# A change to a kernel

A Trainium2 kernel in raw Bass. Each change is traced through the code before it is run; then its result is given, and at the end why.

## The inputs

From the reference program:

~~~python
D_MODEL = 1024
BATCH = 1
SEQ = 512
DEPTH = 2
CHUNK = 64
RMS_EPS = 1e-6
S5_WIDTH = 512
S5_GROUP_CH = 16
S5_GROUPS = S5_WIDTH // S5_GROUP_CH
S5_STATE = 64
ML_HEADS = 4
ML_HEAD_DIM = 128
ML_WIDTH = ML_HEADS * ML_HEAD_DIM
ML_CONV = 4
AB_IN = S5_WIDTH + 3 * ML_WIDTH
AB_OUT = S5_WIDTH + ML_WIDTH
SWA_Q_HEADS = 16
SWA_KV_HEADS = 2
SWA_GROUP = SWA_Q_HEADS // SWA_KV_HEADS
SWA_HEAD_DIM = 64
SWA_WINDOW = 128
SWA_WIN_CHUNKS = SWA_WINDOW // CHUNK
SWA_QKV = (SWA_Q_HEADS + 2 * SWA_KV_HEADS) * SWA_HEAD_DIM
N_REL_BUCKETS = 32
REL_MAX_DIST = 128
D_FF = 2816
FFN_CONV = 3
N_EVEN = (DEPTH + 1) // 2
N_ODD = DEPTH // 2
kernel_name = 'hybrid_s5_mlstm_swa_convffn'
~~~

The reference program's inputs, by name, type and shape:

~~~text
x: float32 [1, 512, 1024]
rel_bias: float32 [32, 16]
norm_mix_g: float32 [2, 1024]
norm_ffn_g: float32 [2, 1024]
norm_final_g: float32 [1024]
ffn_w_up: float32 [2, 1024, 5632]
ffn_conv_w: float32 [2, 3, 2816]
ffn_conv_b: float32 [2, 2816]
ffn_w_down: float32 [2, 2816, 1024]
ab_w_in: float32 [1, 1024, 2048]
s5_log_dt: float32 [1, 32]
s5_a_re: float32 [1, 32, 64]
s5_a_im: float32 [1, 32, 64]
s5_b_re: float32 [1, 32, 64, 16]
s5_b_im: float32 [1, 32, 64, 16]
s5_c_re: float32 [1, 32, 16, 64]
s5_c_im: float32 [1, 32, 16, 64]
s5_d: float32 [1, 512]
s5_w_glu: float32 [1, 512, 512]
ml_conv_w: float32 [1, 4, 512]
ml_conv_b: float32 [1, 512]
ml_w_q: float32 [1, 4, 128, 128]
ml_w_k: float32 [1, 4, 128, 128]
ml_w_gates: float32 [1, 1536, 8]
ml_b_gates: float32 [1, 8]
ml_norm_g: float32 [1, 512]
ab_w_out: float32 [1, 1024, 1024]
swa_w_qkv: float32 [1, 1024, 1280]
swa_b_qkv: float32 [1, 1280]
swa_sinks: float32 [1, 16]
swa_w_o: float32 [1, 1024, 1024]
~~~

## The kernel

This version passes the check below. Parts that the changes do not touch are left out, as marked.

~~~python
from contextlib import ExitStack
import numpy as np
import concourse.bass as bass
from concourse import mybir
P = 128
SEQ = 512
DM = 1024
KB = DM // P
D_FF = 2816
FJ = D_FF // P
HEADS = 4
SB = SEQ // P
GROUPS, GCH, STATE = 32, 16, 64
PAIRS = GROUPS // 2
CH = P // GCH
NCH = SEQ // CH
SUP = 8
HALF_CH = NCH // 2
QH, AHD, WIN = 16, 64, 64
NC = SEQ // WIN
KW = 2 * WIN + 1
EPS = 1e-6
NUM_BANK = (6, 0, 6, 0)
Y_BANK = (4, 6)
EXPM_LOG = 10
T_IN, T_QK = 0, 12
T_O = 13
T_GLU = 17
T_YB = 19
T_YA = 21
T_OUT = 23
T_UP = [27, 113]
T_DN = [T_UP[0] + 2 * FJ, T_UP[1] + 2 * FJ]
T_QKV = T_DN[0] + 3 * KB
NQKV = 10
T_WO = T_QKV + NQKV
T_END = T_DN[1] + 3 * KB
assert T_WO + KB == T_UP[1] and T_END % 2 == 1
O_IN, O_O, O_GLU, O_OUT = 0, 12, 16, 20
O_UP = [28, 98]
O_DN = [O_UP[0] + 2 * FJ, O_UP[1] + 2 * FJ]
O_QKV = O_DN[0] + KB
O_WO = O_QKV + NQKV
assert O_WO + KB == O_UP[1]
RAWS, RING = 2, 4
IN_BANK = (0, 1, 2, 3, 4, 5, 6, 0, 1, 2, 3, 0, 1, 2, 3, 0)
QK_BANK = (1, 2, 3, 0)
E_WIDTH = tuple(SEQ - P * s for s in range(SB))
E_AT = tuple(sum(E_WIDTH[:s]) for s in range(SB))
COLS = {}
def _col(name, n):
    COLS[name] = (sum(w for _, w in COLS.values()), n)
# ... lines 53 to 57 left out
NCOL = sum(w for _, w in COLS.values())
NFIRST = KB + 3 * PAIRS
OUT_TILES = [T_YA, T_YA, T_YA + 1, T_YA + 1] + [T_OUT + k for k in range(4)]
OUT_SPLITS = [None, T_YA + RING, None, T_YA + 1 + RING] + [T_OUT + k + RING for k in range(4)]
WO_TILES = [T_WO + m for m in range(KB)]
WO_SPLITS = [T_WO + m + RING for m in range(KB)]
ITEMS = 2 * KB
WO_FIRST = {14: ((0, 0), (1, 0), (2, 0), (0, 1), (1, 1)), 15: ((2, 1), (3, 0), (3, 1), (0, 2), (1, 2)),
            16: ((2, 2), (3, 2), (0, 3), (1, 3), (2, 3)), 17: ((3, 3), (0, 4), (1, 4), (2, 4), (3, 4)),
            18: ((0, 5), (1, 5), (2, 5), (3, 5))}
def used_count(t):
    return t + 1 if t < T_QK else t if t < T_GLU else t - 2
class Steps:
    def __init__(self, sem):
        self.sem, self.n, self.i, self.per = sem, 0, None, 0
    def up(self, ins):
        ins.then_inc(self.sem, 1)
        self.n += 1
    def value(self):
        return self.n if self.i is None else self.i * self.per + self.n
    def enter(self, i, per):
        self.i, self.per, self.base = i, per, self.n
    def leave(self, iters):
        assert self.n - self.base == self.per, (self.n - self.base, self.per)
        self.i, self.n = None, self.base + self.per * iters
def build(nc, wstream, xT, params, bc, consts, band, outT, u_scratch):
    f32, f32r = mybir.dt.float32, mybir.dt.float32r
    ACT, ALU, AX = mybir.ActivationFunctionType, mybir.AluOpType, mybir.AxisListType
    ctx = ExitStack()
    def sem(name):
        return ctx.enter_context(nc.semaphore(name))
    top = [nc.sbuf_base + (-nc.sbuf_base) % 64]
    def at(name, shape, offset, dt=f32):
        return nc.alloc_sbuf_tensor_at(name, shape, dt, offset=offset)
    def size(shape):
        return (int(np.prod(shape[1:])) * 4 + 63) // 64 * 64
    def sb(name, shape, dt=f32):
        o = top[0]
        top[0] += size(shape)
        return at(name, shape, o, dt)
    raw = sb("raw", [P, RAWS, 8 * P])
    whi = sb("whi", [P, RING, 8 * P], f32r)
    wlo = sb("wlo", [P, RING, 8 * P], f32r)
    xn_at = top[0]
# ... lines 102 to 116 left out
    def col(name, j=0, parts=P):
        o = COLS[name][0] + j
        return prm[0:parts, o:o + 1]
    def cols(name, parts=P):
        o, n = COLS[name]
        return prm[0:parts, o:o + n]
    base = top[0]
    end = nc.sbuf_usable_end
    def plan(*items, start=base):
        o, out = start, []
        for name, shape, dt in items:
            out.append(at(name, shape, o, dt))
            o += size(shape)
        assert o <= end, (items[0][0], o - end)
        return out
# ... lines 132 to 157 left out
    vT = at("vT", [P, HEADS, SEQ], v_at)
    hb = at("hb", [P, 2, SEQ], v_at)
    otok = at("otok", [P, 2, SB, P], v_at + 4096)
    vtok = at("vtok", [P, HEADS, SB, P + 1], xc_at)
    past_v = xc_at + size([P, HEADS, SB, P + 1])
    yaf = at("yaf", [P, 4, SEQ], xc_at)
    lfs = at("lf", [32 + HEADS, SEQ], past_v)
    f_rows = slice(32, 32 + HEADS)
    lf = lfs[f_rows, :]
    arow = at("arow", [HEADS, SEQ], xc_at + 8192 + 4096)
    fcum = at("fcum", [HEADS, SEQ], xc_at + 8192 + 6144)
    wbuf = at("wbuf", [P, 2, SEQ], past_v)
    cdiag = at("cdiag", [P, 2, PAIRS, 2, GCH], sigo_at + 4096)
    nm = at("nm", [32 + HEADS, SEQ], ssum_at - 4096, f32r)
    g8 = at("g8", [104, SEQ], ssum_at)
    tail = sigo_at + 8192 + size([P, 2, PAIRS, NCH]) + 2048
    bcp, xpad, cacc, xcf, ptmp, sm, qq, acol, turn, floor, hsm, selr = plan(
        ("bcp", [P, 4, PAIRS * GCH], f32), ("xpad", [P, 3 + SEQ], f32), ("cacc", [P, SEQ], f32),
        ("xcf", [P, SEQ], f32), ("ptmp", [P, 4, 256], f32), ("sm", [P, 40, PAIRS], f32),
        ("qq", [P, 2, SUP, 2 * PAIRS], f32), ("acol", [P, SB, HEADS], f32),
        ("turn", [P, 2, PAIRS, HALF_CH], f32), ("floor", [P, SB, HEADS], f32), ("hsm", [P, 2, 3, SB], f32), ("selr", [P, HEADS], f32r), start=tail)
    pt_at = tail + 4096 + 2112 + 2 * 2048
    ebuf = at("ebuf", [P, sum(E_WIDTH)], tail + 4096)
    tprod = at("tprod", [P, 2, PAIRS, HALF_CH], gg_at)
    uprod = at("uprod", [P, 2, PAIRS, HALF_CH], gg_at + 4096)
    xr = at("xr", [P, 2, 2, PAIRS, HALF_CH], gg_at + 8192)
    kt = at("kt", [P, SEQ], tail + 4096)
    dmask = at("dmask", [P, SEQ], pt_at)
    skipb = at("skipb", [GCH, SEQ], ssum_at - 2048)
    rtmp = at("rtmp", [P, 2, 2, PAIRS, GCH], tail + 4096 + 2112)
    fre, fim = ff[:, 0, :, :], ff[:, 1, :, :]
    gre, gim = gg[:, 0, :, :], gg[:, 1, :, :]
    (aq, akd, avT, vwin, bandsb, sbuf2, pbuf, ptb, ohi, olo, st) = plan(
        ("aq", [P, 8, SEQ], f32), ("akd", [P, 2, WIN + SEQ], f32), ("avT", [P, WIN + SEQ], f32),
        ("vwin", [P, NC, P], f32), ("bandsb", [P, QH, P], f32), ("sbuf2", [P, 2, 4, KW], f32),
        ("pbuf", [P, 4, 4, KW], f32), ("ptb", [P, 2, SEQ], f32), ("ohi", [P, 8, SEQ], f32r),
        ("olo", [P, 8, SEQ], f32r), ("st", [P, 4, 3, 4], f32))
    assert base + 5 * 16384 + 4096 <= h_at
    outb = at("outb", [P, KB, SEQ], xn_at)
    bank = [ctx.enter_context(nc.psum_tensor(f"bank{b}", [P, SEQ], f32)) for b in range(8)]
    raw_in = [sem(f"raw_in{s}") for s in range(RAWS)]
    half_in = [sem(f"half_in{t}") for t in range(RING)]
    gain_in, half_hi, half_lo = sem("gain_in"), sem("half_hi"), sem("half_lo")
    hi_done, lo_done = sem("hi_done"), sem("lo_done")
    tile_used = sem("tile_used")
    out_freed = sem("out_freed")
    params_in, con_in, bc_in, band_in = sem("params_in"), sem("con_in"), sem("bc_in"), sem("band_in")
    x_in = [sem(f"x_in{k}") for k in range(KB)]
    consts_set = sem("consts_set")
    pads_set = sem("pads_set")
    sq_done, acc_done = sem("sq_done"), sem("acc_done")
    mean_done, rstd_done, rms_done = sem("mean_done"), sem("rstd_done"), sem("rms_done")
    xhi_done, xlo_done = sem("xhi_done"), sem("xlo_done")
    dve_step, act_step, pool_step = sem("dve_step"), sem("act_step"), sem("pool_step")
    conv_done, silu_done, a_done, ahi_done, alo_done = (sem(n) for n in (
        "conv_done", "silu_done", "a_done", "ahi_done", "alo_done"))
    u_saved, u_back = sem("u_saved"), sem("u_back")
    s5_recip, prep_done = sem("s5_recip"), sem("prep_done")
    ybhi_done, ohi_done, olo_done = sem("ybhi_done"), sem("ohi_done"), sem("olo_done")
    yahi_done = sem("yahi_done")
    mconv_done, xcf_done, xchi_done, xclo_done = (sem(n) for n in ("mconv_done", "xcf_done", "xchi_done", "xclo_done"))
    o_scaled, sigo_done = sem("o_scaled"), sem("sigo_done")
    dt_done, g_built, lam_sq = sem("dt_done"), sem("g_built"), sem("lam_sq")
    k_ready, k_copied, k_final, toep_clear, toep_built = (sem(n) for n in (
        "k_ready", "k_copied", "k_final", "toep_clear", "toep_built"))
    m1_ready, m1_copied = sem("m1_ready"), sem("m1_copied")
    s5in_ready, s5in_copied, scan_done = sem("s5in_ready"), sem("s5in_copied"), sem("scan_done")
    qk_ready, gates_ready, gates_copied, fsel_ready = (sem(n) for n in (
        "qk_ready", "gates_ready", "gates_copied", "fsel_ready"))
    absf_done, expf_done, lnf_done, rows_done, sum_rows, floor_cols = (sem(n) for n in (
        "absf_done", "expf_done", "lnf_done", "rows_done", "sum_rows", "floor_cols"))
    acol_ready, acol_copied, vtok_ready, vtok_copied = (sem(n) for n in (
        "acol_ready", "acol_copied", "vtok_ready", "vtok_copied"))
    nmb_ready, floor_set, e_done, sc_ready, w_done, w_used = (sem(n) for n in (
        "nmb_ready", "floor_set", "e_done", "sc_ready", "w_done", "w_used"))
    hsq_done, dsq_done, head_gated, floored, o_turned, hms_added, hfac_done, yb_done = (sem(n) for n in (
        "hsq_done", "dsq_done", "head_gated", "floored", "o_turned", "hms_added", "hfac_done", "yb_done"))
    y_ready, y_copied, yt_ready, gelu_done = (sem(n) for n in (
        "y_ready", "y_copied", "yt_ready", "gelu_done"))
    gahi_done, galo_done, glu_ready, glusig_done, ya_done = (sem(n) for n in (
        "gahi_done", "galo_done", "glu_ready", "glusig_done", "ya_done"))
    x_back, cdiag_set = sem("x_back"), sem("cdiag_set")
    g0_done, g_mid, q_done, q_evac, k_evac, f_done = (sem(n) for n in (
        "g0_done", "g_mid", "q_done", "q_evac", "k_evac", "f_done"))
    kt_copied, kt_ready = sem("kt_copied"), sem("kt_ready")
# ... lines 243 to 258 left out
    HALF = [slice(0, SEQ // 2), slice(SEQ // 2, SEQ)]
    x_free = sem("x_free")
    def tokens(hd, k):
        return bank[NUM_BANK[hd] + k][:, 0:2 * (P + 1)].rearrange("p (t v) -> p t v", v=P + 1)
    last_bank = (bank[(O_DN[1] + KB - 1) % 4], bank[4])
    block = ctx.enter_context(nc.Block())
    def wait_tile_used(eng, t):
        if isinstance(t, tuple):
            eng.wait_ge(tile_used, t[1] * t[2] + used_count(t[0]))
        elif t == T_QK:
            eng.wait_ge(qk_ready, 8)
        elif t in (T_GLU, T_GLU + 1):
            eng.wait_ge(glu_ready, 2 * (t - T_GLU + 1))
        else:
            eng.wait_ge(tile_used, used_count(t))
    @block.sync
    def _(sp):
        pairs_of = wstream[0:T_END - 1].rearrange("(r s) p f -> r s p f", s=RAWS)
        sp.dma_start(prm[:, 0:NFIRST], params[:, 0:NFIRST]).then_inc(gain_in, 16)
        for k in range(KB):
            sp.dma_start(xin[:, k, :], xT[:, k, :]).then_inc(x_in[k], 16)
            if k < 4:
                part = slice(512 * (k % 2), 512 * (k % 2) + 512)
                sp.dma_start(raw[:, k // 2, part], wstream[k // 2][:, part]).then_inc(
                    raw_in[k // 2] if k % 2 else half_in[k // 2], 16)
            if k == 4:
                sp.dma_start(prm[:, NFIRST:NCOL], params[:, NFIRST:NCOL]).then_inc(params_in, 16)
        for t in (2, 3):
            for k in range(2):
# ... lines 288 to 290 left out
                else:
                    sp.wait_ge(half_lo, t - 1)
                sp.dma_start(raw[:, t % RAWS, part], wstream[t][:, part]).then_inc(
                    raw_in[t % RAWS] if k else half_in[t], 16)
        sp.dma_start(con[:, :, :], consts).then_inc(con_in, 16)
        def load(t, s, need):
            sp.wait_ge(lo_done, need)
            sp.dma_start(raw[:, s, :], wstream[t]).then_inc(raw_in[s], 16)
        def loads(t0, t1):
            with sp.Fori(t0 // 2, t1 // 2) as r:
                need0, need1 = sp.snap(r * 2 - 1), sp.snap(r * 2)
                sp.wait_ge(lo_done, need0)
                sp.dma_start(raw[:, 0, :], pairs_of[r, 0]).then_inc(raw_in[0], 16)
                sp.wait_ge(lo_done, need1)
                sp.dma_start(raw[:, 1, :], pairs_of[r, 1]).then_inc(raw_in[1], 16)
        sp.dma_start(bcp[:, :, :], bc).then_inc(bc_in, 16)
        for t in range(4, 9):
            load(t, t % RAWS, t - 1)
        sp.wait_ge(out_freed, 4)
        sp.dma_start(u_scratch.rearrange("m p s c -> p m (s c)"), uperm[:, :, :]).then_inc(u_saved, 16)
# ... lines 311 to 313 left out
        def gather(s):
            src = u_scratch.rearrange("m (g i) s c -> i (m g) s c", i=GCH)[:, :, CH - 1 - s, :]
            sp.dma_start(uc[s * GCH:(s + 1) * GCH, :, :], src).then_inc(u_back, 16)
        for t in range(11, 15):
            gather(t - 11)
            load(t, t % RAWS, t - 1)
        load(15, 1, 14)
        for s in range(4, CH):
            gather(s)
        for t in range(16, 21):
            load(t, t % RAWS, t - 1)
        sp.wait_ge(k_final, 1)
        for ts, free, need in (((5, 4), toep_mid, 1), ((7, 6), toep_clear, 1), ((3, 2, 1, 0), toep_clear, 2)):
# ... lines 327 to 351 left out
    def _(pool):
        steps = Steps(pool_step)
        G = nc.gpsimd
        def do(ins):
            steps.up(ins)
        def settle():
            pool.wait_ge(pool_step, steps.value())
# ... lines 359 to 364 left out
        def sum_squares(first):
            for m in range(KB):
                add_square(KB * first + m, m)
        def add_square(n, m):
            pool.wait_ge(sq_done, n + 1)
            if m == 0:
                pool.wait_ge(mean_done, n // KB)
                G.tensor_copy(ssum[:, :], sq[:, m % 2, :]).then_inc(acc_done, 1)
            else:
                pool.wait_ge(acc_done, n)
                G.tensor_tensor(ssum[:, :], ssum[:, :], sq[:, m % 2, :], ALU.add).then_inc(acc_done, 1)
        pool.wait_ge(gain_in, 16)
        lr, den, dt = sm[:, 0, :], sm[:, 26, :], sm[:, 39, :]
        li, ni = cols("aim"), sm[:, 1, :]
# ... lines 379 to 381 left out
        def tt(o, a, b, op):
            do(G.tensor_tensor(o, a, b, op))
        def ts(o, a, s1, op0, s2=None, op1=ALU.bypass):
            if s2 is None:
                do(G.tensor_scalar(o, a, s1, None, op0))
            else:
                do(G.tensor_scalar(o, a, s1, s2, op0, op1))
        def both(ap):
            return ap.unsqueeze(1).to_broadcast([P, 2] + list(ap.shape)[1:])
        def product(a, b0, b1, t=Tt, u=Uu):
            tt(t, a, both(b0), ALU.mult)
            tt(u, a, both(b1), ALU.mult)
            settle()
# ... lines 395 to 442 left out
        BB = bcp[:, 0:2, :].rearrange("p r (a b) -> p r a b", b=GCH)
        def wide(ap):
            return ap.unsqueeze(1).unsqueeze(3).to_broadcast([P, 2, PAIRS, GCH])
        def g_step(s, src, br, bi, last=None):
            tt(T5, src, wide(br), ALU.mult)
            tt(U5, src, wide(bi), ALU.mult)
            settle()
            tt(gg[:, 0, :, s * GCH:(s + 1) * GCH], T5[:, 0], U5[:, 1], ALU.subtract)
            ins = G.tensor_tensor(gg[:, 1, :, s * GCH:(s + 1) * GCH], T5[:, 1], U5[:, 0], ALU.add)
            steps.up(ins) if last is None else ins.then_inc(last, 1)
            if last is None:
                settle()
# ... lines 455 to 502 left out
        CC = bcp[:, 2:4, :].rearrange("p r (a b) -> p r a b", b=GCH)
# ... lines 504 to 521 left out
        def turned_by(dst, src, back, after_sum=0):
            tt(tprod[:, :, :, :], src, turn[:, 0:1, :, :].to_broadcast([P, 2, PAIRS, HALF_CH]), ALU.mult)
            if after_sum:
                pool.wait_ge(hms_added, after_sum)
            tt(uprod[:, :, :, :], src, turn[:, 1:2, :, :].to_broadcast([P, 2, PAIRS, HALF_CH]), ALU.mult)
            settle()
            tt(dst[:, 0], tprod[:, 0], uprod[:, 1], ALU.add if back else ALU.subtract)
            return G.tensor_tensor(dst[:, 1], tprod[:, 1], uprod[:, 0], ALU.subtract if back else ALU.add)
        part = [xs[:, :, :, HALF_CH * b:HALF_CH * (b + 1)] for b in range(2)]
# ... lines 531 to 568 left out
    def _(act):
        steps = Steps(act_step)
        A = nc.scalar.activation
        def split_hi(t, i=0, per=0):
            act.wait_ge(raw_in[t % RAWS], i * (8 * per) + 16 * (t // RAWS + 1))
            if t >= RING:
                wait_tile_used(act, (t - RING, i, per) if per else t - RING)
            A(whi[:, t % RING, :], raw[:, t % RAWS, :], ACT.Copy).then_inc(hi_done, 1)
        def square(src, n, slot, i=0, per=0):
            if n >= 2:
                act.wait_ge(acc_done, i * per + n - 1)
            A(sq[:, slot, :], src, ACT.Square).then_inc(sq_done, 1)
        def last_factor():
            act.wait_ge(out_freed, O_DN[1])
            for hf in range(2):
                act.wait_ge(half_added, hf + 1)
                if hf == 0:
                    act.wait_ge(acc_done, 5 * KB - 2)
                A(sq[:, (KB - 1) % 2, HALF[hf]], h[:, KB - 1, HALF[hf]], ACT.Square).then_inc(half_squared, 1)
                if hf == 0:
                    act.preload_act_table_set("natural_log_exp_and_others")
                act.wait_ge(half_mean, hf + 1)
                A(rstd[:, HALF[hf]], bank[7 - hf][:, HALF[hf]], ACT.Ln, bias=prm[:, NCOL:NCOL + 1]).then_inc(half_log, 1)
                act.wait_ge(half_log, hf + 1)
                A(rstd[:, HALF[hf]], rstd[:, HALF[hf]], ACT.Exp, scale=-0.5).then_inc(half_factor, 1)
        def row_sum_hi(n):
            act.wait_ge(acc_done, KB * (n + 1))
            A(sum_hi[:, :], ssum[:, :], ACT.Copy).then_inc(sum_high, 1)
        def row_factor(n):
            if n:
                row_sum_hi(n)
            act.preload_act_table_set("natural_log_exp_and_others")
            act.wait_ge(mean_done, n + 1)
            if n:
                act.wait_ge(out_freed, (0, O_GLU, O_DN[0], O_WO)[n])
            A(rstd[:, :], bank[7][:, :], ACT.Ln, bias=prm[:, NCOL:NCOL + 1]).then_inc(rms_done, 1)
            act.wait_ge(rms_done, n + 1)
            A(rstd[:, :], rstd[:, :], ACT.Exp, scale=-0.5).then_inc(rstd_done, 1)
        act.wait_ge(consts_set, 1)
        act.preload_act_table_set("natural_log_exp_and_others")
        act.wait_ge(gain_in, 16)
        A(sm[:, 39, :], cols("ldt"), ACT.Exp).then_inc(dt_done, 1)
        for k in range(KB):
            act.wait_ge(x_in[k], 16)
            A(xhi[:, k, :], xin[:, k, :], ACT.Copy, scale=col("g_mix0", k)).then_inc(xhi_done, 1)
            t, part = k // 2, slice(512 * (k % 2), 512 * (k % 2) + 512)
            act.wait_ge(raw_in[t % RAWS] if k % 2 else half_in[t], 16 * (t // RAWS + 1) if k % 2 else 16)
            A(whi[:, t, part], raw[:, t % RAWS, part], ACT.Copy).then_inc(hi_done if k % 2 else half_hi, 1)
        for m in range(KB):
            square(xin[:, m, :], m, m % 2)
        row_sum_hi(0)
        split_hi(RING)
        row_factor(0)
        act.wait_ge(bc_in, 16)
        A(bcp[:, 3, :], bcp[:, 3, :], ACT.Copy, scale=-1.0).then_inc(c_negated, 1)
        for t in range(1, 10):
            split_hi(t + RING)
            if 5 <= t < 9:
                m = t - 5
                act.wait_ge(mconv_done, m + 1)
                if m:
                    act.wait_ge(xclo_done, m)
                A(xcf[:, :], bank[7][:, :], ACT.Silu).then_inc(xcf_done, 1)
                act.wait_ge(xcf_done, m + 1)
                A(xchi[:, m, :], xcf[:, :], ACT.Copy).then_inc(xchi_done, 1)
        act.wait_ge(c_negated, 1)
        act.wait_ge(pads_set, 1)
        for f in range(2):
            r = slice(STATE * f, STATE * f + STATE)
            A(cdiag[r, :, :, f, :], bcp[r, 2:4, :].rearrange("p r (j i) -> p r j i", i=GCH),
              ACT.Copy).then_inc(cdiag_set, 1)
        split_hi(T_QK + 2)
        for hd in range(HEADS):
            act.wait_ge(qk_ready, hd + 1)
            A(qT[:, hd, :], bank[QK_BANK[hd]][:, :], ACT.Copy).then_inc(q_evac, 1)
        split_hi(T_QK + 3)
        for hd in range(HEADS):
            act.wait_ge(qk_ready, HEADS + hd + 1)
            A(kT[:, hd, :], bank[QK_BANK[hd]][:, :], ACT.Copy).then_inc(k_evac, 1)
        split_hi(T_QK + RING)
        for b in range(8):
            act.wait_ge(m1_ready, b + 1)
            dst = (m1re if b < 4 else m1im)[:, 4 * (b % 4):4 * (b % 4) + 4, :]
            A(dst, bank[4 + b % 4][:, :].rearrange("p (j q) -> p j q", q=P), ACT.Copy).then_inc(m1_copied, 1)
        act.wait_ge(k_ready, 1)
        A(kt[:, :], bank[3][:, :], ACT.Copy).then_inc(kt_copied, 1)
        for r in range(2):
            act.wait_ge(s5in_ready, r + 1)
            for k in range(2):
                ins = A(xs[:, r, 8 * k:8 * k + 8, 1:NCH],
                        bank[4 + 2 * r + k][:, :].rearrange("p (j c) -> p j c", c=NCH)[:, :, 0:NCH - 1], ACT.Copy)
            ins.then_inc(s5in_copied, 1)
        for hd in range(HEADS):
            act.wait_ge(vtok_ready, hd + 1)
            if hd == HEADS - 1:
                A(vtok[:, :, :, P:P + 1], ones[:, 0:HEADS * SB].rearrange("p (h s o) -> p h s o", s=SB, o=1), ACT.Copy)
            A(vtok[:, hd, :, 0:P], bank[4 + hd][:, :].rearrange("p (s v) -> p s v", v=P),
              ACT.Copy).then_inc(vtok_copied, 1)
        act.preload_act_table_set("natural_log_exp_and_others")
        act.wait_ge(fsel_ready, 1)
        A(lf, bank[0][f_rows, :], ACT.Abs).then_inc(absf_done, 1)
        A(selr[0:32 + HEADS, :], cols("selg", 32 + HEADS)[:, 0:HEADS], ACT.Copy).then_inc(sel_set, 1)
        act.wait_ge(absf_done, 1)
        A(lf, lf, ACT.Exp, scale=-1.0).then_inc(expf_done, 1)
        act.wait_ge(expf_done, 1)
        A(lf, lf, ACT.Ln, bias=1.0).then_inc(lnf_done, 1)
        act.wait_ge(min_done, 1)
        act.wait_ge(radius_done, 1)
        radius = bank[1][:, :].rearrange("p (j c) -> p j c", c=HALF_CH)
        A(radius[:, :, 0:1], ones[:, 0:1].unsqueeze(2).to_broadcast([P, PAIRS, 1]), ACT.Copy, scale=0.0)
        A(radius[:, :, 1:], sm[:, 23, :].unsqueeze(2).to_broadcast([P, PAIRS, HALF_CH - 1]),
          ACT.Copy).then_inc(radius_set, 1)
        split_hi(T_O + RING)
        split_hi(T_O + 1 + RING)
        def decay(hd, s):
            act.wait_ge(nmb_ready, hd + 1)
            act.wait_ge(masked, hd + 1)
            if hd:
                act.wait_ge(w_done, SB * (hd - 1) + s + 1)
            ins = A(ebuf[:, E_AT[s]:E_AT[s] + P], dmask[:, P * s:P * s + P], ACT.Exp, bias=acol[:, s, hd:hd + 1])
            if s < SB - 1:
                ins = A(ebuf[:, E_AT[s] + P:E_AT[s] + E_WIDTH[s]], bank[2][:, P * (s + 1):], ACT.Exp,
                        bias=acol[:, s, hd:hd + 1])
            ins.then_inc(e_done, 1)
        def head_squares(hd):
            act.wait_ge(w_used, SB * (hd + 1))
            for k in range(2):
                ins = A(hsm[:, hd % 2, 0, 2 * k:2 * k + 2], tokens(hd, k)[:, :, P], ACT.Square, scale=EPS ** 0.5)
            ins.then_inc(dsq_done, 1)
            if hd >= 2:
                act.wait_ge(o_turned, hd - 1)
            for t in range(SB):
                ins = A(otok[:, hd % 2, t, :], tokens(hd, t // 2)[:, t % 2, 0:P], ACT.Square, scale=float(P) ** -0.5,
                        accum_out=hsm[:, hd % 2, 1, t:t + 1])
            ins.then_inc(hsq_done, 1)
        def head_factor(hd):
            act.wait_ge(hms_added, hd + 1)
            steps.up(A(hsm[:, hd % 2, 2, :], hsm[:, hd % 2, 2, :], ACT.Ln))
            act.wait_ge(act_step, steps.value())
            A(hsm[:, hd % 2, 2, :], hsm[:, hd % 2, 2, :], ACT.Exp, scale=-0.5).then_inc(hfac_done, 1)
        def head_hi(hd):
            act.wait_ge(head_gated, hd + 1)
            A(xhi[:, 4 + hd, :], hb[:, hd % 2, :], ACT.Copy).then_inc(ybhi_done, 1)
        def s5_output(q):
            act.wait_ge(y_ready, q + 1)
            for f in range(2):
                first = 4 * (q % 2) + 2 * f
                A(ysb[:, q // 2, :, first:first + 2, :].rearrange("p t j i -> p j t i"),
                  bank[Y_BANK[q % 2] + f][:, 0:2 * P].rearrange("p (j t i) -> p j t i", t=CH, i=GCH),
                  ACT.Copy).then_inc(y_copied, 1)
        def s5_gelu(half):
            for k in range(2):
                act.wait_ge(yt_ready, 2 * half + k + 1)
                A(ga[:, 2 * half:2 * half + 2, :].rearrange("p f (c t) -> p f c t", t=CH)[:, :, :, 4 * k:4 * k + 4],
                  bank[2 + k][:, :].rearrange("p (t f c) -> p f c t", f=2, c=NCH),
                  ACT.Gelu_apprx_tanh).then_inc(gelu_done, 1)
            act.wait_ge(gelu_done, 2 * half + 2)
            for m in (2 * half, 2 * half + 1):
                A(xhi[:, m, :], ga[:, m, :], ACT.Copy).then_inc(gahi_done, 1)
        act.wait_ge(acol_copied, 1)
        for s in range(SB):
# ... lines 730 to 737 left out
        for hd in range(HEADS):
# ... lines 739 to 744 left out
            if hd == 0:
                act.wait_ge(scan_done, 1)
                A(toep[:, 4:6, :, :], ones[:, 0:GCH].unsqueeze(1).unsqueeze(1).to_broadcast([P, 2, GROUPS, GCH]), ACT.Copy,
                  scale=0.0).then_inc(toep_mid, 1)
            if hd >= 2:
# ... lines 750 to 764 left out
        def gate(m):
            act.wait_ge(glu_ready, m + 1)
            A(gsig[:, m, :], bank[4 + m][:, :], ACT.Sigmoid).then_inc(glusig_done, 1)
        def gated_hi(m):
            act.wait_ge(out_freed, O_GLU + m + 1)
            A(xhi[:, m, :], yaf[:, m, :], ACT.Copy).then_inc(yahi_done, 1)
        gate(0)
        gate(1)
# ... lines 773 to 779 left out
        def fresh_hi(g, m):
            A(xhi[:, m, :], h[:, m, :], ACT.Copy, scale=col(g, m)).then_inc(xhi_done, 1)
        def freed_hi(g, b):
            act.wait_ge(x_free, b + 1)
            fresh_hi(g, b)
        def mixed_squares(splits, o0, n, g):
            for m in range(KB - 1):
                if splits[m]:
                    split_hi(splits[m])
                act.wait_ge(out_freed, o0 + m + 1)
                square(h[:, m, :], KB * n + m, m % 2)
            for b in range(KB - 1):
                freed_hi(g, b)
            act.wait_ge(out_freed, o0 + KB)
            fresh_hi(g, KB - 1)
            square(h[:, KB - 1, :], KB * n + KB - 1, (KB - 1) % 2)
            split_hi(splits[KB - 1])
        def attended_squares(splits, o0, n, g):
            for m in range(KB):
                if m < KB - 1:
                    split_hi(splits[m])
                act.wait_ge(out_freed, o0 + m + 1)
                fresh_hi(g, m)
                square(h[:, m, :], KB * n + m, m % 2)
            split_hi(splits[KB - 1])
        def mlp(l):
            t0, d0 = T_UP[l], T_DN[l]
            with act.Fori(0, FJ // 2) as i:
                for jj in range(2):
# ... lines 809 to 813 left out
                    act.wait_ge(a_done, i * 2 + (j + 1))
                    A(ahi[:, i * 2 + jj, :], abuf[:, :], ACT.Copy).then_inc(ahi_done, 1)
            n = 1 + 2 * l + 1
            def down(i, last):
                for s in range(12):
# ... lines 819 to 822 left out
                    if ends:
                        act.wait_ge(out_freed, i * 4 + (O_DN[l] + m + 1))
                        square(h[:, i * 4 + m, :], KB * n + m, m % 2, i, 4)
                        if l == 0:
                            o = COLS["g_mix1"][0] + m
                            A(xhi[:, i * 4 + m, :], h[:, i * 4 + m, :], ACT.Copy,
                              scale=prm[:, bass.ds(i * 4 + o, 1)]).then_inc(xhi_done, 1)
                        if not (last and s >= 8):
# ... lines 831 to 841 left out
        def item_exp(w):
            act.wait_ge(asc_done, w + 1)
            if w >= 4:
                act.wait_ge(apt_ready, w - 3)
            for j in range(4):
                ins = A(pbuf[:, w % 4, j, :], sbuf2[:, w % 2, j, :], ACT.Exp, bias=st[:, w % 4, 0, j:j + 1],
                        accum_out=st[:, w % 4, 1, j:j + 1])
            ins.then_inc(aexp_done, 1)
        def item_probs(v):
            act.wait_ge(apt_ready, v + 1)
            if v >= 2:
                act.wait_ge(ao_ready, v - 1)
            A(ptb[:, v % 2, :], bank[6][:, :], ACT.Copy).then_inc(apt_copied, 1)
        def item_hi(v):
            act.wait_ge(ao_ready, v + 1)
            A(ohi[:, v // 2, 256 * (v % 2):256 * (v % 2) + 256], bank[7][:, 0:256], ACT.Copy).then_inc(ohi_done, 1)
        for m in range(3):
            split_hi(T_QKV + m + RING)
            if m == 1:
                for b in range(2):
                    act.wait_ge(vwin_ready, b + 1)
                    A(vwin[:, 4 * b:4 * b + 4, :], bank[4 + b][:, :].rearrange("p (c v) -> p c v", v=P),
                      ACT.Copy).then_inc(vwin_copied, 1)
        for s in range(ITEMS + 3):
            if 2 <= s < ITEMS + 2:
                item_probs(s - 2)
            if s >= 3:
                item_hi(s - 3)
            if s < ITEMS:
                item_exp(s)
            if s % 2 and s < 14:
                split_hi(T_QKV + 3 + s // 2 + RING)
        attended_squares(WO_SPLITS, O_WO, 3, "g_ffn1")
        row_factor(3)
        mlp(1)
        last_factor()
    @block.vector
    def _(dve):
        steps = Steps(dve_step)
        V = nc.vector
        def settle():
            dve.wait_ge(dve_step, steps.value())
        def split_lo(t, i=0, per=0):
            dve.wait_ge(hi_done, i * per + (t + 1))
            V.tensor_tensor(wlo[:, t % RING, :], raw[:, t % RAWS, :], whi[:, t % RING, :].bitcast(f32),
                            ALU.subtract).then_inc(lo_done, 1)
        def operand_lo(src, g, k, m):
            dve.wait_ge(xhi_done, KB * k + m + 1)
            V.scalar_tensor_tensor(out=xlo[:, m, :], in0=src[:, m, :], scalar=col(g, m),
                                   in1=xhi[:, m, :].bitcast(f32), op0=ALU.mult,
                                   op1=ALU.subtract).then_inc(xlo_done, 1)
        def row_sum_lo(n):
            dve.wait_ge(sum_high, n + 1)
            V.tensor_tensor(sum_lo[:, :], ssum[:, :], sum_hi[:, :].bitcast(f32), ALU.subtract).then_inc(sum_split, 1)
        dve.wait_ge(gain_in, 16)
        for k in range(KB):
            dve.wait_ge(x_in[k], 16)
            dve.wait_ge(xhi_done, k + 1)
            V.scalar_tensor_tensor(out=xlo[:, k, :], in0=xin[:, k, :], scalar=col("g_mix0", k),
                                   in1=xhi[:, k, :].bitcast(f32), op0=ALU.mult,
                                   op1=ALU.subtract).then_inc(xlo_done, 1)
            t, part = k // 2, slice(512 * (k % 2), 512 * (k % 2) + 512)
            dve.wait_ge(hi_done if k % 2 else half_hi, t + 1)
            V.tensor_tensor(wlo[:, t, part], raw[:, t % RAWS, part], whi[:, t, part].bitcast(f32),
                            ALU.subtract).then_inc(lo_done if k % 2 else half_lo, 1)
        dve.wait_ge(params_in, 16)
        for m in range(KB):
            dve.wait_ge(sq_done, m + 1)
            if m:
                dve.wait_ge(acc_done, m)
                V.tensor_tensor(ssum[:, :], ssum[:, :], sq[:, m % 2, :], ALU.add).then_inc(acc_done, 1)
            else:
                V.tensor_copy(ssum[:, :], sq[:, 0, :]).then_inc(acc_done, 1)
        row_sum_lo(0)
        wait_tile_used(dve, 0)
        split_lo(RING)
        dve.wait_ge(lam_sq, 1)
        V.reciprocal(sm[:, 26, :], sm[:, 26, :]).then_inc(s5_recip, 1)
        dve.wait_ge(rstd_done, 1)
        dve.wait_ge(pads_set, 1)
        dve.wait_ge(con_in, 16)
        def wide(ap):
            return ap.unsqueeze(1).unsqueeze(3).to_broadcast([P, 2, PAIRS, GCH])
        t5, u5 = gtmp, bank[5][:, :].rearrange("p (r j i) -> p r j i", r=2, i=GCH)
        qp = bank[4][:, 0:2 * SUP * PAIRS].rearrange("p (r k j) -> p r k j", r=2, j=PAIRS)
        def g_step(s):
            steps.up(V.tensor_tensor(t5[:, :, :, :], gg[:, :, :, 0:GCH], wide(qp[:, 0, s - 1, :]), ALU.mult))
            steps.up(V.tensor_tensor(u5, gg[:, :, :, 0:GCH], wide(qp[:, 1, s - 1, :]), ALU.mult))
            settle()
            part = slice(s * GCH, (s + 1) * GCH)
            steps.up(V.tensor_tensor(gg[:, 0, :, part], t5[:, 0], u5[:, 1], ALU.subtract))
            V.tensor_tensor(gg[:, 1, :, part], t5[:, 1], u5[:, 0], ALU.add).then_inc(g_mid, 1)
            settle()
            dve.wait_ge(g_mid, s)
        c2 = bcp[:, 2:4, :].rearrange("p r (j i) -> p r j i", i=GCH)
        def turned_half(n):
            b, r = n // 2, n % 2
            dve.wait_ge(radius_set, 1)
            dve.wait_ge(turned, b + 1)
            if b:
                dve.wait_ge(carry_done, 1)
            x = xr[:, b, r, :, :].rearrange("p j c -> p (j c)")
            V.tensor_tensor_scan(x, bank[1][:, :], x, 0.0, ALU.mult, ALU.add).then_inc(turned_scan, 1)
        qr = bank[2][:, 0:2 * SUP * PAIRS].rearrange("p (r k j) -> p r k j", r=2, j=PAIRS)
        ur = bank[1][:, :].rearrange("p (r j i) -> p r j i", r=2, i=GCH)
        def read_out(s):
            steps.up(V.tensor_tensor(rtmp[:, 0], c2, wide(qr[:, 0, s, :]), ALU.mult))
            steps.up(V.tensor_tensor(ur, c2, wide(qr[:, 1, s, :]), ALU.mult))
            settle()
            part = slice(s * GCH, (s + 1) * GCH)
            steps.up(V.tensor_tensor(ff[:, 0, :, part], rtmp[:, 0, 0], ur[:, 1], ALU.add))
            V.tensor_tensor(ff[:, 1, :, part], rtmp[:, 0, 1], ur[:, 0], ALU.subtract).then_inc(f_done, 1)
            settle()
            dve.wait_ge(f_done, s + 1)
        def out_gate(m):
            wait_tile_used(dve, T_O + m)
            V.tensor_tensor(sigo[:, m, :], bank[IN_BANK[O_O + m]][:, :], rstd[:, :], ALU.mult).then_inc(out_freed, 1)
        def conv_lo(m):
            dve.wait_ge(xchi_done, m + 1)
            V.tensor_tensor(xclo[:, m, :], xcf[:, :], xchi[:, m, :].bitcast(f32),
                            ALU.subtract).then_inc(xclo_done, 1)
# ... lines 963 to 1035 left out
        V.scalar_tensor_tensor(out=lf_p, in0=bank[0][f_rows, :], scalar=0.0, in1=lf,
                               op0=ALU.min, op1=ALU.subtract).then_inc(min_done, 1)
# ... lines 1038 to 1051 left out
        V.scalar_tensor_tensor(out=nm[f_rows, :], in0=peak, scalar=-1.0, in1=nm[0:HEADS, :].bitcast(f32),
                               op0=ALU.mult, op1=ALU.subtract).then_inc(rows_done, 1)
# ... lines 1054 to 1059 left out
        def weights(k):
            hd, s = k // SB, k % SB
            dve.wait_ge(e_done, k + 1)
            dve.wait_ge(sc_ready, k + 1)
            if k >= 2:
                dve.wait_ge(w_used, k - 1)
            V.scalar_tensor_tensor(out=wbuf[:, k % 2, 0:SEQ - P * s], in0=bank[4 + k % 2][:, 0:SEQ - P * s],
                                   scalar=float(P) ** -0.5, in1=ebuf[:, E_AT[s]:E_AT[s] + E_WIDTH[s]],
                                   op0=ALU.mult, op1=ALU.mult).then_inc(w_done, 1)
        def mask_decay(hd):
            dve.wait_ge(nmb_ready, hd + 1)
            V.tensor_tensor(dmask[:, :].rearrange("p (s k) -> p s k", k=P),
                            bank[2][:, :].rearrange("p (s k) -> p s k", k=P),
                            later.unsqueeze(1).to_broadcast([P, SB, P]), ALU.add).then_inc(masked, 1)
        def head_floor(hd):
            dve.wait_ge(floor_set, 1)
            dve.wait_ge(dsq_done, hd + 1)
            V.scalar_tensor_tensor(out=hsm[:, hd % 2, 0, :], in0=floor[:, :, hd], scalar=EPS, in1=hsm[:, hd % 2, 0, :],
                                   op0=ALU.mult, op1=ALU.max).then_inc(floored, 1)
        def head_sum(hd):
            dve.wait_ge(floored, hd + 1)
            dve.wait_ge(hsq_done, hd + 1)
            V.tensor_tensor(hsm[:, hd % 2, 2, :], hsm[:, hd % 2, 0, :], hsm[:, hd % 2, 1, :],
                            ALU.add).then_inc(hms_added, 1)
        def head_scale(hd):
            dve.wait_ge(hfac_done, hd + 1)
            for k in range(2):
                ins = V.tensor_tensor(otok[:, hd % 2, 2 * k:2 * k + 2, :], tokens(hd, k)[:, :, 0:P],
                                      hsm[:, hd % 2, 2, 2 * k:2 * k + 2].unsqueeze(2).to_broadcast([P, 2, P]), ALU.mult)
            ins.then_inc(o_scaled, 1)
        def head_gate(hd):
            dve.wait_ge(o_turned, hd + 1)
            if hd >= 2:
                dve.wait_ge(yb_done, hd - 1)
            dve.wait_ge(sigo_done, hd + 1)
            V.scalar_tensor_tensor(out=hb[:, hd % 2, :], in0=bank[3][:, :], scalar=col("mlg", hd),
                                   in1=sigo[:, hd, :], op0=ALU.mult, op1=ALU.mult).then_inc(head_gated, 1)
        def head_lo(hd):
            dve.wait_ge(ybhi_done, hd + 1)
            V.tensor_tensor(xlo[:, 4 + hd, :], hb[:, hd % 2, :], xhi[:, 4 + hd, :].bitcast(f32),
                            ALU.subtract).then_inc(yb_done, 1)
# ... lines 1101 to 1139 left out
        def gated_lo(m):
            dve.wait_ge(yahi_done, m + 1)
            V.tensor_tensor(xlo[:, m, :], yaf[:, m, :], xhi[:, m, :].bitcast(f32),
                            ALU.subtract).then_inc(ya_done, 1)
        def gated(m):
            dve.wait_ge(glusig_done, m + 1)
            V.tensor_tensor(yaf[:, m, :], ga[:, m, :], gsig[:, m, :], ALU.mult).then_inc(out_freed, 1)
# ... lines 1147 to 1156 left out
        def add_residual(tiles, o0, m):
            wait_tile_used(dve, tiles[m])
            V.tensor_tensor(h[:, m, :], h[:, m, :], bank[(o0 + m) % 4][:, :], ALU.add).then_inc(out_freed, 1)
# ... lines 1160 to 1176 left out
        def attended_residual(tiles, splits, o0, g, n):
            for m in range(KB):
                add_residual(tiles, o0, m)
                if m < KB - 1:
                    split_lo(splits[m])
                dve.wait_ge(out_freed, o0 + m + 1)
                operand_lo(h, g, n, m)
            split_lo(splits[KB - 1])
            row_sum_lo(n)
            dve.wait_ge(rstd_done, n + 1)
# ... lines 1187 to 1193 left out
                    def tap(k):
                        o = COLS[fw][0] + FJ * k + jj
                        return prm[:, bass.ds(i * 2 + o, 1)]
# ... lines 1197 to 1221 left out
            def gained(m):
                dve.wait_ge(out_freed, O_DN[1] + m + 1)
                steps.up(V.tensor_scalar(outb[:, m, :], h[:, m, :], col("g_fin", m), None, ALU.mult))
# ... lines 1225 to 1307 left out
        def invert(w):
            dve.wait_ge(aexp_done, w + 1)
            V.reciprocal(st[:, w % 4, 2, :], st[:, w % 4, 1, :]).then_inc(asum_inv, 1)
        def item_lo(v):
            part = slice(256 * (v % 2), 256 * (v % 2) + 256)
            dve.wait_ge(ohi_done, v + 1)
            V.tensor_tensor(olo[:, v // 2, part], bank[7][:, 0:256], ohi[:, v // 2, part].bitcast(f32),
                            ALU.subtract).then_inc(olo_done, 1)
# ... lines 1316 to 1334 left out
        def add_half(hf):
            dve.wait_ge(half_ready, hf + 1)
            V.tensor_tensor(h[:, KB - 1, HALF[hf]], h[:, KB - 1, HALF[hf]], last_bank[hf][:, HALF[hf]],
                            ALU.add).then_inc(half_added, 1)
        def scale_half(hf, m0, m1):
            out = outb[:, m0:m1, HALF[hf]]
            V.tensor_tensor(out, out, rstd[:, HALF[hf]].unsqueeze(1).to_broadcast([P, m1 - m0, SEQ // 2]),
                            ALU.mult).then_inc(out_done, 1)
        def scale_last(hf):
            V.scalar_tensor_tensor(out=outb[:, KB - 1, HALF[hf]], in0=h[:, KB - 1, HALF[hf]], scalar=col("g_fin", KB - 1),
                                   in1=rstd[:, HALF[hf]], op0=ALU.mult, op1=ALU.mult).then_inc(out_done, 1)
# ... lines 1346 to 1349 left out
        add_half(1)
        scale_half(0, 4, KB - 1)
        dve.wait_ge(half_added, 2)
        scale_last(0)
        dve.wait_ge(half_factor, 2)
        scale_last(1)
        scale_half(1, KB - 2, KB - 1)
        for m in (4, 2, 0):
            scale_half(1, m, m + 2)
    @block.tensor
    def _(pe):
        MM = nc.tensor.matmul
        def block3(dst, slot, b, rhi, rlo, start, stop):
            wh, wl = whi[:, slot, b * P:(b + 1) * P], wlo[:, slot, b * P:(b + 1) * P]
            MM(dst, wh, rhi, start=start, stop=False)
            MM(dst, wh, rlo, start=False, stop=False)
            return MM(dst, wl, rhi, start=False, stop=stop)
        def product(t, o, i=0, per=0, fresh=None, frees=False):
            pe.wait_ge(lo_done, i * per + (t + 1))
            if o >= 4:
                pe.wait_ge(out_freed, i * per + (o - 3))
            for b in range(KB):
                if fresh is not None:
                    pe.wait_ge(fresh[0], fresh[1] + b + 1)
                ins = block3(bank[o % 4][:, :], t % RING, b, xhi[:, b, :], xlo[:, b, :], b == 0, b == KB - 1)
                if frees and b < KB - 1:
                    ins.then_inc(x_free, 1)
            ins.then_inc(tile_used, 1)
        def mean(n):
            pe.wait_ge(sum_split, n + 1)
            MM(bank[7][:, :], mean_r[:, :], sum_hi[:, :], start=True, stop=False)
            MM(bank[7][:, :], mean_r[:, :], sum_lo[:, :], start=False, stop=True).then_inc(mean_done, 1)
        def transpose(dst, src, k):
            return nc.tensor.transpose(dst, src, ident[0:k, 0:k])
        pe.wait_ge(consts_set, 1)
        for _ in range(10):
            MM(bank[6][:, 0:P], ones[:, :], ones[:, :], start=True, stop=True)
        for t in range(RING):
            for b in (2 * t, 2 * t + 1):
                def column(w, m):
                    return w[:, t, (4 * (b % 2) + m) * P:(4 * (b % 2) + m + 1) * P]
                pe.wait_ge(xhi_done, b + 1)
                pe.wait_ge(hi_done if b % 2 else half_hi, t + 1)
                for m in range(4):
                    MM(bank[m][:, :], column(whi, m), xhi[:, b, :], start=b == 0, stop=False)
                pe.wait_ge(xlo_done, b + 1)
                for m in range(4):
                    MM(bank[m][:, :], column(whi, m), xlo[:, b, :], start=False, stop=False)
                pe.wait_ge(lo_done if b % 2 else half_lo, t + 1)
                for m in range(4):
                    ins = MM(bank[m][:, :], column(wlo, m), xhi[:, b, :], start=False, stop=b == KB - 1)
            ins.then_inc(tile_used, 1)
        mean(0)
        def project(t, o):
            pe.wait_ge(lo_done, t + 1)
            need = max([k + 1 for k in range(o) if IN_BANK[k] == IN_BANK[o]] + [0])
            if need:
                pe.wait_ge(out_freed, need)
            for b in range(KB):
                ins = block3(bank[IN_BANK[o]][:, :], t % RING, b, xhi[:, b, :], xlo[:, b, :],
                             b == 0, b == KB - 1)
            ins.then_inc(tile_used, 1)
        for t in range(RING, 12):
            project(t, t)
        pe.wait_ge(lo_done, T_QK + 1)
        pe.wait_ge(xclo_done, HEADS)
        for b in range(8):
            hd = b % 4
            if b < 4:
                pe.wait_ge(out_freed, max(k + 1 for k in range(12) if IN_BANK[k] == QK_BANK[hd]))
            else:
                pe.wait_ge(q_evac, hd + 1)
            block3(bank[QK_BANK[hd]][:, :], T_QK % RING, b, xchi[:, hd, :], xclo[:, hd, :], True,
                   True).then_inc(qk_ready, 1)
        pe.wait_ge(k_evac, 1)
        project(T_O, O_O)
        def s5_in_turned(b):
            if b >= 4:
                pe.wait_ge(m1_copied, b - 3)
            for k in range(4):
                ins = transpose(bank[4 + b % 4][:, k * P:(k + 1) * P],
                                (gre if b < 4 else gim)[:, 4 * (b % 4) + k, :], P)
            ins.then_inc(m1_ready, 1)
        pe.wait_ge(con_in, 16)
        pe.wait_ge(out_freed, 7)
# ... lines 1435 to 1483 left out
        def broadcast_max(hd):
            if hd:
                pe.wait_ge(e_done, SB * hd)
            else:
                pe.wait_ge(sel_set, 1)
            MM(bank[2][:, :], selr[0:32 + HEADS, hd:hd + 1].to_broadcast([32 + HEADS, P]), nm[:, :],
               start=True, stop=True).then_inc(nmb_ready, 1)
        def head_scores(k):
            hd, s = k // SB, k % SB
            if k >= 2:
                pe.wait_ge(w_done, k - 1)
            MM(bank[4 + k % 2][:, 0:SEQ - P * s], kT[:, hd, s * P:(s + 1) * P], qT[:, hd, s * P:],
               start=True, stop=True).then_inc(sc_ready, 1)
        def turn_output(hd):
            pe.wait_ge(o_scaled, hd + 1)
            if hd:
                pe.wait_ge(head_gated, hd)
            for t in range(SB):
                ins = transpose(bank[3][:, P * t:P * t + P], otok[:, hd % 2, t, :], P)
            ins.then_inc(o_turned, 1)
        def s5_output(q):
            def y(f, cg, jj):
                return bank[Y_BANK[q % 2] + f][NCH * cg:NCH * cg + NCH, jj * P:(jj + 1) * P]
# ... lines 1507 to 1521 left out
        def s5_transposes(half):
            pe.wait_ge(y_copied, 4 * half + 4)
            for k in range(2):
                if half:
                    pe.wait_ge(gelu_done, k + 1)
                for t in range(4 * k, 4 * k + 4):
                    src = ysb[:, half, t, :, :].rearrange("p j i -> p (j i)")
                    ins = transpose(bank[2 + k][:, (t % 4) * P:(t % 4 + 1) * P], src, P)
                ins.then_inc(yt_ready, 1)
# ... lines 1531 to 1575 left out
        def glu_block(b, m):
            ins = block3(bank[4 + m][:, :], (T_GLU + m // 2) % RING, 4 * (m % 2) + b, xhi[:, b, :],
                         xlo[:, b, :], b == 0, b == 3)
            if b == 3:
                ins.then_inc(glu_ready, 1)
        def yb_block(b, m):
            ins = block3(bank[m][:, :], (T_YB + m // 2) % RING, 4 * (m % 2) + b - 4, xhi[:, b, :], xlo[:, b, :],
                         b == 4, False)
            if b == KB - 1 and m % 2:
                ins.then_inc(tile_used, 1)
# ... lines 1586 to 1632 left out
            def down(i, m):
                pe.wait_ge(out_freed, i * 4 + (O_DN[l] + m - 3))
                for part, ks in enumerate(parts):
                    t = T_DN[l] + 3 * m + part
                    pe.wait_ge(lo_done, i * 12 + (t + 1))
                    for k in ks:
                        if k == 0 or k == FJ - 2:
                            pe.wait_ge(alo_done, FJ * (l + 1) - (2 if k == 0 else 0))
                        ins = block3(bank[(O_DN[l] + m) % 4][:, :], t % RING, k - ks[0], ahi[:, k, :],
                                     alo[:, k, :], k == 0, k == FJ - 1)
                    ins.then_inc(tile_used, 1)
# ... lines 1644 to 1663 left out
        def last_mean(hf):
            if hf == 0:
                pe.wait_ge(acc_done, KB * 5 - 1)
                pe.wait_ge(rms_done, 4)
            MM(bank[7 - hf][:, HALF[hf]], mean_w, ssum[:, HALF[hf]], start=True, stop=False)
            pe.wait_ge(half_squared, hf + 1)
            MM(bank[7 - hf][:, HALF[hf]], mean_w, sq[:, (KB - 1) % 2, HALF[hf]], start=False,
               stop=True).then_inc(half_mean, 1)
# ... lines 1672 to 1698 left out
        def item_probs(v):
            pe.wait_ge(anorm_done, v + 1)
            if v:
                pe.wait_ge(apt_copied, v)
            for k in range(4):
                ins = transpose(bank[6][:, k * P:(k + 1) * P], pbuf[:, v % 4, k, 0:P], P)
            ins.then_inc(apt_ready, 1)
# ... lines 1706 to 1720 left out
        def wo_block(m, b):
            t, o = T_WO + m, O_WO + m
            if b == 0:
                pe.wait_ge(lo_done, t + 1)
                pe.wait_ge(out_freed, o - 3)
            pe.wait_ge(olo_done, 2 * b + 2)
            return block3(bank[o % 4][:, :], t % RING, b, ohi[:, b, :], olo[:, b, :], b == 0, b == KB - 1)
# ... lines 1728 to 1757 left out
def _tile(w):
    k = w.shape[0] // P
    return w.reshape(k, P, P).transpose(1, 0, 2).reshape(P, k * P)
def _tiles(w):
    return [_tile(w[:, c:c + P]) for c in range(0, w.shape[1], P)]
def _columns(v):
    return v.reshape(-1, P).T
def _bucket():
    rel = (np.arange(2 * WIN)[None, :] - WIN) - np.arange(WIN)[:, None]
    n = np.abs(rel)
    scaled = np.log(np.maximum(n, 1) / 8) / np.log(128 / 8) * 8
    large = np.minimum(8 + scaled.astype(np.int32), 15)
    return (rel > 0).astype(np.int32) * 16 + np.where(n < 8, n, large)
def kernel(**inputs):
# ... lines 1772 to 1788 left out
    def mlp(l):
        up = _tiles(a["ffn_w_up"][l])
        out = []
        for j in range(FJ):
            out += [up[j], up[FJ + j]]
        for w in _tiles(a["ffn_w_down"][l]):
            for k0, k1 in ((0, 8), (8, 15), (15, FJ)):
                part = w[:, k0 * P:k1 * P]
                out.append(np.concatenate([part, np.zeros((P, (8 - k1 + k0) * P), f32)], axis=1))
        return out
# ... lines 1799 to 1808 left out
    def pairs(v):
        v = v.reshape((PAIRS, P) + v.shape[2:])
        return np.moveaxis(v, 0, 1)
    prm = np.zeros((P, NCOL), f32)
    def put(name, v):
        o, n = COLS[name]
        assert v.shape[1] == n, name
        prm[:v.shape[0], o:o + n] = v
# ... lines 1817 to 1850 left out
    aps = {k: nc.dram_tensor(k, v.shape, dt, kind="ExternalInput").ap() for k, v in arrays.items()}
    outT = nc.dram_tensor("outT", (P, KB, SEQ), dt, kind="ExternalOutput").ap()
    u_scratch = nc.dram_tensor("u_scratch", (4, P, CH, NCH), dt, kind="Internal").ap()
# ... lines 1854 to 1858 left out
~~~

## The check

Each version is built for the chip and then run in the instruction-level simulator with its race detector on. The run must end, and the outputs must be finite and agree with the reference within bounds. A version can fail by a data race, a semaphore race, a deadlock, NaN or inf, wrong values, a read of memory that it has not written, or a refusal by the build. The simulator fills memory that was never written with NaN and refuses most reads of bytes that still belong to an earlier tile.

## Change 1, to the kernel above

~~~diff
--- before.py
+++ after.py
@@ -197,7 +197,7 @@
     bank = [ctx.enter_context(nc.psum_tensor(f"bank{b}", [P, SEQ], f32)) for b in range(8)]
     raw_in = [sem(f"raw_in{s}") for s in range(RAWS)]
     half_in = [sem(f"half_in{t}") for t in range(RING)]
-    gain_in, half_hi, half_lo = sem("gain_in"), sem("half_hi"), sem("half_lo")
+    gain_in, first_hi, half_hi, half_lo = sem("gain_in"), sem("first_hi"), sem("half_hi"), sem("half_lo")
     hi_done, lo_done = sem("hi_done"), sem("lo_done")
     tile_used = sem("tile_used")
     out_freed = sem("out_freed")
@@ -613,7 +613,8 @@
             A(xhi[:, k, :], xin[:, k, :], ACT.Copy, scale=col("g_mix0", k)).then_inc(xhi_done, 1)
             t, part = k // 2, slice(512 * (k % 2), 512 * (k % 2) + 512)
             act.wait_ge(raw_in[t % RAWS] if k % 2 else half_in[t], 16 * (t // RAWS + 1) if k % 2 else 16)
-            A(whi[:, t, part], raw[:, t % RAWS, part], ACT.Copy).then_inc(hi_done if k % 2 else half_hi, 1)
+            if k:
+                A(whi[:, t, part], raw[:, t % RAWS, part], ACT.Copy).then_inc(hi_done if k % 2 else half_hi, 1)
         for m in range(KB):
             square(xin[:, m, :], m, m % 2)
         row_sum_hi(0)
@@ -893,6 +894,8 @@
         def row_sum_lo(n):
             dve.wait_ge(sum_high, n + 1)
             V.tensor_tensor(sum_lo[:, :], ssum[:, :], sum_hi[:, :].bitcast(f32), ALU.subtract).then_inc(sum_split, 1)
+        dve.wait_ge(half_in[0], 16)
+        V.tensor_copy(whi[:, 0, 0:512], raw[:, 0, 0:512]).then_inc(first_hi, 1)
         dve.wait_ge(gain_in, 16)
         for k in range(KB):
             dve.wait_ge(x_in[k], 16)
@@ -901,7 +904,7 @@
                                    in1=xhi[:, k, :].bitcast(f32), op0=ALU.mult,
                                    op1=ALU.subtract).then_inc(xlo_done, 1)
             t, part = k // 2, slice(512 * (k % 2), 512 * (k % 2) + 512)
-            dve.wait_ge(hi_done if k % 2 else half_hi, t + 1)
+            dve.wait_ge(*((hi_done, t + 1) if k % 2 else (half_hi, t) if k else (first_hi, 1)))
             V.tensor_tensor(wlo[:, t, part], raw[:, t % RAWS, part], whi[:, t, part].bitcast(f32),
                             ALU.subtract).then_inc(lo_done if k % 2 else half_lo, 1)
         dve.wait_ge(params_in, 16)
@@ -1389,7 +1392,7 @@
                 def column(w, m):
                     return w[:, t, (4 * (b % 2) + m) * P:(4 * (b % 2) + m + 1) * P]
                 pe.wait_ge(xhi_done, b + 1)
-                pe.wait_ge(hi_done if b % 2 else half_hi, t + 1)
+                pe.wait_ge(*((hi_done, t + 1) if b % 2 else (half_hi, t) if b else (first_hi, 1)))
                 for m in range(4):
                     MM(bank[m][:, :], column(whi, m), xhi[:, b, :], start=b == 0, stop=False)
                 pe.wait_ge(xlo_done, b + 1)
~~~

### Trace

1. Hunks in order.
 - Semaphores: `first_hi` is added between `gain_in` and `half_hi`.
 - ScalarE start loop: the `whi[:, t, part]` copy is under `if k:`, so k=0 no longer writes `whi[:, 0, 0:512]` nor increments `half_hi`.
 - VectorE, before `gain_in`: wait on `half_in[0]`, then `tensor_copy` of `raw[:, 0, 0:512]` into `whi[:, 0, 0:512]`, incrementing `first_hi`.
 - VectorE loop: the even-k wait becomes `(half_hi, t)`, or `(first_hi, 1)` at k=0.
 - TensorE start loop: the same substitution, with b for k.

2. Count of `half_hi`. ScalarE now increments it at k=2, 4, 6 only, giving 1, 2, 3 for t=1, 2, 3. VectorE and TensorE wait `half_hi >= t`: 1 at k=2, 2 at k=4, 3 at k=6. Each value is met exactly by the copy it names. A remaining `t + 1` would ask for 4 at t=3 and hang, but both printed waiters have changed. ScalarE is the only incrementer, so no other increment can fill a count.

3. Count of `hi_done`. Odd k still gives 1, 2, 3, 4 at t=0..3, and the odd waits keep `t + 1`. `split_lo(RING)` waits for `hi_done` 5, met by `split_hi(RING)`. Nothing shifts.

4. Is the source of the new copy written? The sync queue issues `raw[:, 0, 0:512]` at k=0 with `half_in[0]` +16; k=2 goes to `half_in[1]`, and later halves go to `half_in[t]` for t=2, 3. So `half_in[0]` receives a single DMA's 16, and the wait is for the full 16. The Trainium skill's DMA page says only the full 16 means that all data landed. ScalarE's own wait on that semaphore remains at k=0, a second reader of a count that nothing visible clears.

5. Operand legality. Both sides are SBUF, 128 partitions from 0, 512 four-byte elements. The destination is f32r, as `wlo` and `xlo` already are when VectorE writes them. Is the split still right if this engine rounds differently? The low part is `raw` minus the stored `whi` bits, so it takes up whatever residue the copy leaves, and the three products use the same high part.

6. Read after write on VectorE itself. At k=0 the subtract reads `whi[:, 0, 0:512]`, written by the copy in the same queue. The skill's VectorE page warns that the per-op DRAIN does not make a same-engine read after write safe. Here `dve.wait_ge(*(first_hi, 1))` stands just before the subtract, so completion is awaited.

7. TensorE, t=0, b=0. It waits `xhi_done` 1 and `first_hi` 1, then reads columns m=0..3 of `whi[:, 0, 0:512]`, exactly the copied range. At b=1 the range 512:1024 comes from ScalarE under `hi_done` 1. For b=2 it is `half_hi` 1, for b=6 `half_hi` 3. The later `wlo` wait, `half_lo` t+1, is unchanged and still has four increments.

8. Reuse of `raw` slot 0, first half. Tile 2's DMA waits, in the printed branch, `half_lo >= t - 1`, which is 1. That increment is the k=0 subtract, issued after the `first_hi` wait; thus both VectorE reads of the old bytes are complete. ScalarE no longer reads them at all. Lines 288 to 290, the other branch, are left out.

9. Reuse of `whi` slot 0. `split_hi(RING)` on ScalarE overwrites it after `wait_tile_used(act, 0)`, i.e. `tile_used >= 1`. Is the VectorE write ordered with it now that the writer is another engine? TensorE waited `first_hi` and `half_lo` 1 before finishing tile 0 and incrementing `tile_used`. The chain copy, `first_hi`, TensorE, `tile_used`, ScalarE covers the write, and the chain subtract, `half_lo`, TensorE, `tile_used`, ScalarE covers the subtract's read.

10. Could the early wait block? VectorE's first wait needs only the DMA issued after the first parameter load and `x_in[0]`; that sync-queue prefix contains no wait. ScalarE's k=0 needs `consts_set`, `gain_in`, `x_in[0]` and `half_in[0]`, none of which VectorE's loop supplies in the printed lines. VectorE then needs `xhi_done` 1 from ScalarE, and tile 2 needs `half_lo` 1; no cycle forms. Semaphores: the printed names come to about 115, so one more should fit unless the sixteen left-out lines hold too many.

11. Weighing. The riskiest new access is TensorE's and VectorE's read of `whi[:, 0, 0:512]` under a new writer; `(first_hi, 1)` on both closes it, while `tile_used` closes the slot's reuse. The shifted `half_hi` counts agree on every trip. The forecast is that the version should pass.

Verdict before the run: it passes the check (chance of passing: 94 in 100).

### Result

The version passed the check. It also gave the right result on a Trainium2 chip.

## Why change 1 passed

A near version failed with a semaphore race:

~~~text
SemaphoreRace: Activation (I-771) increments semaphore 107:half_hi from 1 to 2 and is not ordered after DVE (I-1900)'s wait for it >= 1, which can be met by DVE (I-1894) (incremented it to 1) and also by this update: on hardware the wait may pass after either.
~~~

From that version to this one:

~~~diff
--- before.py
+++ after.py
@@ -198,5 +198,5 @@
     raw_in = [sem(f"raw_in{s}") for s in range(RAWS)]
     half_in = [sem(f"half_in{t}") for t in range(RING)]
-    gain_in, half_hi, half_lo = sem("gain_in"), sem("half_hi"), sem("half_lo")
+    gain_in, first_hi, half_hi, half_lo = sem("gain_in"), sem("first_hi"), sem("half_hi"), sem("half_lo")
     hi_done, lo_done = sem("hi_done"), sem("lo_done")
     tile_used = sem("tile_used")
@@ -896,5 +896,5 @@
             V.tensor_tensor(sum_lo[:, :], ssum[:, :], sum_hi[:, :].bitcast(f32), ALU.subtract).then_inc(sum_split, 1)
         dve.wait_ge(half_in[0], 16)
-        V.tensor_copy(whi[:, 0, 0:512], raw[:, 0, 0:512]).then_inc(half_hi, 1)
+        V.tensor_copy(whi[:, 0, 0:512], raw[:, 0, 0:512]).then_inc(first_hi, 1)
         dve.wait_ge(gain_in, 16)
         for k in range(KB):
@@ -905,5 +905,5 @@
                                    op1=ALU.subtract).then_inc(xlo_done, 1)
             t, part = k // 2, slice(512 * (k % 2), 512 * (k % 2) + 512)
-            dve.wait_ge(hi_done if k % 2 else half_hi, t + 1)
+            dve.wait_ge(*((hi_done, t + 1) if k % 2 else (half_hi, t) if k else (first_hi, 1)))
             V.tensor_tensor(wlo[:, t, part], raw[:, t % RAWS, part], whi[:, t, part].bitcast(f32),
                             ALU.subtract).then_inc(lo_done if k % 2 else half_lo, 1)
@@ -1393,5 +1393,5 @@
                     return w[:, t, (4 * (b % 2) + m) * P:(4 * (b % 2) + m + 1) * P]
                 pe.wait_ge(xhi_done, b + 1)
-                pe.wait_ge(hi_done if b % 2 else half_hi, t + 1)
+                pe.wait_ge(*((hi_done, t + 1) if b % 2 else (half_hi, t) if b else (first_hi, 1)))
                 for m in range(4):
                     MM(bank[m][:, :], column(whi, m), xhi[:, b, :], start=b == 0, stop=False)
~~~

In the passing version the left half of tile 0 in `whi` is written by VectorE, while ScalarE, through `if k:`, still writes the left halves of tiles 1, 2 and 3. Two engines now produce what one counter used to count.

The near version let both count on `half_hi`. VectorE's copy (I-1894) raised it to 1, and VectorE's own wait for 1 (I-1900, likely the k=0 wait) followed. ScalarE's increment (I-771, likely its k=2 copy) comes after waits on `consts_set`, `gain_in`, `x_in`, `raw_in` and `half_in` only, so nothing orders it after that wait or after VectorE's copy. It could supply the 1 instead. The subtract and, by the same count, TensorE's b=0 wait could then pass before the copy had finished; that outcome on a chip is not run.

In this version `first_hi` has one increment, the VectorE copy, and `(first_hi, 1)` guards both consumers at k=0 and b=0. `half_hi` in the printed lines has ScalarE alone, reaching 1, 2, 3 at k=2, 4, 6, and `(half_hi, t)` asks for 1, 2, 3. Before the change ScalarE alone incremented `half_hi`, four times in its own order.

The rule, that a wait must not be reachable through different unordered increments, comes from the message. That VectorE's per-op DRAIN does not make a same-engine read after write safe comes from the Trainium skill's VectorE page.

The trace in hindsight. Step 2 decided it: ScalarE is the only printed incrementer of `half_hi`, so "no other increment can fill a count"; the near version broke exactly this. Recounted: 1, 2, 3 at k=2, 4, 6; `hi_done` 1 to 4, then 5; printed semaphores 118 with `first_hi`, which fits "about 115". Step 6 named the needed wait but did not weigh a shared counter. Step 8 rested partly on the left-out branch before `sp.wait_ge(half_lo, t - 1)`, and step 10's semaphore total left the unprinted names open; the passing build settles the space for semaphores. The chip result settles step 5's doubt about the engine change only for the inputs run.

To carry over. When one of several copies counted on a semaphore moves to another engine, check whether a wait could be met by either engine's increment, and recount every waiter if the moved copy gets its own semaphore.
